# A change to a kernel

A Trainium2 kernel in Tile. Each change is traced through the code before it is run; then its result is given, and at the end why.

## The inputs

From the reference program:

~~~python
D_MODEL = 1024
BATCH = 1
SEQ = 512
DEPTH = 1
GRID_W = 64
CTX_LEN = 256
EPS = 1e-6
MLA_HEADS = 4
MLA_Q_LORA = 256
MLA_KV_LORA = 128
MLA_NOPE = 128
MLA_ROPE = 64
MLA_V = 128
MLA_WIDTH = MLA_HEADS * MLA_V
ROPE_BASE = 10000.0
ATTN_BLOCK = 128
HG_HEADS = 4
HG_K = 128
HG_V = 64
HG_WIDTH = HG_HEADS * HG_V
HG_CHUNK = 64
FN_GROUPS = 4
FN_GROUP_DIM = 64
FN_WIDTH = FN_GROUPS * FN_GROUP_DIM
MIX_WIDTH = MLA_WIDTH + HG_WIDTH + FN_WIDTH
FFN_HIDDEN = -(-8 * D_MODEL // (3 * 256)) * 256
O_CQ = 0
O_CKV = O_CQ + MLA_Q_LORA
O_KR = O_CKV + MLA_KV_LORA
O_HQ = O_KR + MLA_ROPE
O_HFF = O_HQ + HG_HEADS * HG_K
O_HFB = O_HFF + HG_HEADS * HG_K
O_HI = O_HFB + HG_HEADS * HG_K
O_HG = O_HI + HG_WIDTH
O_FN = O_HG + HG_WIDTH
IN_WIDTH = O_FN + FN_WIDTH
DEPTH_2 = 2
D_FF = 4 * D_MODEL
NORM_EPS = 1e-6
N_EVEN = (DEPTH_2 + 1) // 2
N_ODD = DEPTH_2 // 2
GDN_HEADS = 8
GDN_HEAD_DIM = 64
GDN_WIDTH = GDN_HEADS * GDN_HEAD_DIM
GDN_CONV = 4
GDN_CHUNK = 64
SC_CONV = 3
NSA_HEADS = 16
def setup_inputs(seed=0):
    out = dict(first_inputs(seed))
    for name, value in second_inputs(seed + 1).items():
        if name != "x":
            out[name + "_2"] = value
    return out
def setup_inputs(seed=0):
    import zlib
    import numpy as np
    out = dict(_drawn_inputs(seed))
    spreads = {}
    factors = {'norm1_g': 4.46,
     'q_norm_g': 8.0,
     'kv_norm_g': 8.0,
     'hg_norm_g': 7.572,
     'mix_norm_2': 38.477,
     'mlp_norm_2': 200.0,
     'final_norm_2': 190.141,
     'ev_o_norm_2': 200.0,
     'od_cmp_pos_2': 200.0,
     'norm2_g': 8.0,
     'od_cmp_k_w1_2': 23.272,
     'od_cmp_k_w2_2': 23.176,
     'od_w_in_2': 8.0,
     'od_cmp_v_w1_2': 8.0,
     'od_cmp_v_w2_2': 8.0,
     'od_w_out_2': 8.0}
    for name, (base, spread) in spreads.items():
        noise = np.random.default_rng([zlib.crc32(name.encode()), seed]).standard_normal(out[name].shape)
        drawn = base * np.exp(spread * noise) if base else spread * noise
        out[name] = jnp.asarray(drawn.astype(out[name].dtype))
    for name, factor in factors.items():
        out[name] = (out[name] * factor).astype(out[name].dtype)
    return out
~~~

## The kernel

This version passes the check below. Parts that the changes do not touch are left out, as marked.

~~~python
# ... lines 1 to 5 stand in the diff
from concourse import mybir
F32 = mybir.dt.float32
F32R = mybir.dt.float32r
U32 = mybir.dt.uint32
I32 = mybir.dt.int32
AF = mybir.ActivationFunctionType
OP = mybir.AluOpType
AX = mybir.AxisListType
PSUM = bass.MemoryType.PSUM
D = 1024
T = 512
# ... lines 17 to 42 left out
NCST = _cst_cols()
NCST2 = _cst2_cols()
TAB = ["mcos", "msin"]
class Body:
    def __init__(self, tc, I, O, dbg=None, stop=None):
        self.tc, self.nc, self.I, self.O = tc, tc.nc, I, O
        self.dbg = dbg or {}
        self.stop = stop
        self.side, self.ticks, self.done = [], 1, set()
    def pool(self, name, bufs, **k):
        return self.es.enter_context(self.tc.tile_pool(name=name, bufs=bufs, reuse_waits="tile", **k))
    def tags(self, **k):
        for n, bufs in k.items():
            self.pools[n] = self.pool(n, bufs)
    def psum(self, **k):
        for n, bufs in k.items():
            self.pools[n] = self.pool(n, bufs, space=PSUM)
    def t(self, tag, shape, dtype=F32, name=None):
        return self.pools[tag].tile(list(shape), dtype, name=name or tag, tag=tag)
    def sm(self, shape, dtype=F32, name="sm"):
        return self.psm_.tile(shape, dtype, name=name, tag="sm")
    def bank(self, shape=(128, 512), name="bk", tag="b"):
        return self.pools[tag].tile(list(shape), F32, name=name, tag=tag)
    def bank2(self, shape=(128, 1024), name="bb"):
        return self.pools["bb"].tile(list(shape), F32, name=name, tag="bb")
    def debug(self, name, ap, dst=None):
        if name in self.dbg:
            d = self.O[name] if dst is None else dst(self.O[name])
            self.nc.sync.dma_start(d, ap)
    def split(self, hi, lo, src):
        self.nc.scalar.copy(hi, src)
        self.nc.vector.tensor_tensor(lo, src, hi.bitcast(F32), OP.subtract)
    def wload(self, name, idx, kt, w, eng=None):
        nc = self.nc
        n = kt * w
        self.tick()
        raw = self.praw.tile([128, n], F32, name="raw", tag="raw")
        nc.sync.dma_start(raw, self.I[name][idx])
        hi = self.phi.tile([128, n], F32R, name="whi", tag="whi")
        lo = self.plo.tile([128, n], F32R, name="wlo", tag="wlo")
        nc.scalar.copy(hi, raw)
        (eng or nc.vector).tensor_tensor(lo, raw, hi.bitcast(F32), OP.subtract)
        return hi.rearrange("p (k w) -> p k w", k=kt), lo.rearrange("p (k w) -> p k w", k=kt)
    def tick(self):
        for _ in range(self.ticks):
            if self.side:
                self.side.pop(0)()
# ... lines 90 to 94 left out
    def fmg(self, out, W, c0, cn, h, cols=slice(None)):
        wh, wl = W
        kt = wh.shape[1]
        for k in range(kt):
            self.mm3(out, wh[:, k, c0:c0 + cn], wl[:, k, c0:c0 + cn], h[0](k)[:, cols], h[1](k)[:, cols],
                     k == 0, k == kt - 1)
            yield
    def fm(self, *a, **k):
# ... lines 103 to 109 stand in the diff
            try:
                d = next(e[1])
                e[0] = d if isinstance(d, str) else n + d
            except StopIteration:
                self.lights.remove(e)
        def force():
            light(next(e for e in self.lights if due(e, True)))
        with self.tc.manual_schedule(engines={mybir.EngineType.PE}):
            for need in heavy:
                n += 1
                for e in list(self.lights):
                    if due(e):
                        light(e)
                while need and need not in self.done:
# ... lines 124 to 135 stand in the diff
        nc = self.nc
        nc.vector.tensor_scalar(v, ss, 1.0 / n, 1e-6, op0=OP.mult, op1=OP.add)
        nc.vector.tensor_scalar(r.bitcast(I32), v.bitcast(I32), -0.5, float(0x5f3759df), op0=OP.mult, op1=OP.add)
        for _ in range(3):
            nc.vector.tensor_tensor(a, r, r, OP.mult)
# ... lines 141 to 143 left out
    def rsq_sm(self, ss, n, w):
        t = self.prs.tile([128, 3, 8], F32, name="rs", tag="rs")
        return self.rsq(ss, n, *[t[:, i, :w] for i in range(3)])
    def by_token(self, out, sq, n=1, sel=None):
        w = sq(0).shape[1] // 128
        sel = self.ones[:, 0:1] if sel is None else sel
# ... lines 150 to 154 left out
    def spread(self, out, r, D, lhs=None):
        w = r.shape[1]
        lhs = self.ones if lhs is None else lhs
        self.nc.vector.tensor_tensor(D.rearrange("p (t i) -> p t i", t=w), self.ident[:, None, :].to_broadcast([128, w, 128]),
                                     r[:, :, None].to_broadcast([128, w, 128]), OP.mult)
# ... lines 160 to 162 left out
    def vcol(self, n, i=None):
        v, (o, w) = (self.vec, VEC[n]) if n in VEC else (self.vec2, VEC2[n])
        return v[:, o:o + w] if i is None else v[:, o + i:o + i + 1]
    def phase(self):
        st = ExitStack()
        self.es = st
        return st
    def run(self):
        with ExitStack() as es:
            self.es = es
            self.pools = {}
            self.pc = self.pool("cst", 1)
# ... lines 175 to 177 left out
            self.psm_ = self.pool("sm", 12)
            self.prs = self.pool("rs", 2)
            self.tags(s=12, w=5)
            for ph in (self.block1, self.ffn1, self.gdn, self.mlp0, self.nsa, self.mlp1):
                if ph == self.ffn1:
                    self.pn = self.pool("pn", 1)
                    cst2 = self.pn.tile([128, NCST2], F32, name="cst2")
                    self.nc.sync.dma_start(cst2, self.I["cst2"])
                    self.vec2 = self.pn.tile([128, NV2], F32, name="vec2")
                    self.nc.sync.dma_start(self.vec2, self.I["vec2"])
                    self.c = lambda n: cst2[:, CST2[n][0]:CST2[n][0] + CST2[n][1]]
                with self.phase():
                    ph()
                self.es = es
                if self.stop == ph.__name__:
                    return
    def block1(self):
        self.tags(hp0=3, hp1=3, hw0=4, hw1=4, st0=3, st1=3, fc=2, V=2, o=4)
        self.p1 = self.pool("p1", 1)
        outer = self.es
        with self.phase():
            self.psum(b=2, hb0=1, hb1=1, bb=2)
            self.block1_in(self.start())
        with self.phase():
            self.psum(b=2, bb=3)
# ... lines 203 to 205 left out
    def mod_piece(self, pm, g, k, half):
        nc = self.nc
        raw = self.praw.tile([128, 1024], F32, name="raw", tag="raw")
        c = g * 2048 + half * 1024
        nc.sync.dma_start(raw, self.I["w_mod"][k * 128:(k + 1) * 128, c:c + 1024])
        for j in range(2):
            q = 32 * (2 * half + j)
            nc.tensor.matmul(pm[q:q + 32, :], self.cs[:, k, :], raw[:, j * 512:(j + 1) * 512], start=k == 0, stop=k == 7)
    def mod_turn(self, pm, g):
        nc = self.nc
        sm = self.t("w", [128, 512], name="mods")
        nc.vector.tensor_copy(sm, pm)
        pt = self.bank((128, 4, 128), name="pmt")
# ... lines 219 to 225 left out
    def start(self):
        nc, I = self.nc, self.I
        self.vec = self.pc.tile([128, NV], F32, name="vec")
        nc.sync.dma_start(self.vec, I["vec"])
        xt, ct = [self.t("s", [128, 4, 512]) for _ in range(2)], self.t("s", [128, 8, 256])
# ... lines 231 to 234 left out
        self.cs = self.p1.tile([128, 8, 32], F32, name="cs")
# ... lines 236 to 240 left out
        self.ident = c("ident")
# ... lines 242 to 277 left out
        G = self.p1.tile([128, 8, 2], F32, name="G1")
# ... lines 279 to 297 left out
    def block1_in(self, modulate_ctx):
# ... lines 299 to 302 left out
        def gates(d, blk):
            F, FC = self.t("s", [128, 4, 4, 128], name="F"), self.t("fc", [128, 2, 4, 128])
            for m in range(4):
                W = self.wload("w_in", blk + m, 8, 128)
# ... lines 307 to 312 left out
        def project(blk, h, evac):
            W = self.wload("w_in", blk, 8, 128)
            z = self.bank(name="z")
            self.fm(z, W, 0, 128, h)
            evac(z)
# ... lines 318 to 322 left out
        def token_major(blk, n, evac):
            W = [self.wload("w_tm", blk + i, 4, 256) for i in range(2)]
            for t in range(n):
                z = self.bank(name="zt")[:, :256]
                for i in range(2):
                    self.tm(z, W[i], self.hx if t < 4 else self.hc, slice((t % 4) * 128, (t % 4) * 128 + 128),
                            k0=4 * i, last=i == 1)
                evac(t, z)
        def latent():
            t = self.t("s", [128, 2, 768], name="ckv")
            self.ckv, self.kr = t[:, 0], t[:, 1]
            for m, dst in ((0, self.ckv), (1, self.kr)):
                W = self.wload("w_in", 12 + m, 8, 128)
# ... lines 336 to 394 left out
        pt = self.bank((128, 4, 128), name="kbt", tag=f"hb{d}")
        for h in range(4):
            nc.tensor.transpose(pt[:, h], KBc[:, h], self.ident)
        kt = self.t(f"hw{d}", [128, 4, 128], name="kt")
# ... lines 399 to 415 left out
        S = None
        for c in ((0, 1), (1, 0))[d]:
            S = self.hg_advance(d, KC[:, c], self.V(4 + c), Tt[:, c], S)
        F, Q = flat(F4), flat(self.Q)
# ... lines 420 to 487 left out
        cat = self.t("s", [128, 2, 2, 512], F32R, name="cat")
# ... lines 489 to 525 left out
        W = self.wload("w_fourier", 0, 2, 256)
        cat = self.t("s", [128, 2, 2, 512], F32R, name="cat")
# ... lines 528 to 539 left out
    def mla_prepare(self):
# ... lines 541 to 547 left out
        ss = self.bank2(name="ss")
# ... lines 549 to 562 left out
        KS = self.t("s", [128, 2, 768], F32R, name="KS")
        KS = [KS[:, 0], KS[:, 1]]
        self.split(KS[0], KS[1], self.kr)
        q = [lambda k: qn[:, 0, k], lambda k: qn[:, 1, k]]
        W = self.wload("w_uqr", 0, 2, 256)
        QS = self.t("s", [128, 4, 512], F32R, name="QS")
# ... lines 569 to 579 left out
        self.kvn, self.qn, self.KS, self.QS = kvn, q, KS, QS
    def mla(self):
        nc = self.nc
        kvn, q, KS, QS = self.kvn, self.qn, self.KS, self.QS
        W = self.wload("w_ukv", 0, 1, 1024)
# ... lines 585 to 592 left out
        def head(h):
            K = self.t("s", [128, 2, 768], F32R, name="KN")
# ... lines 595 to 601 left out
            QN = QNs[-1][:, h % 2]
# ... lines 603 to 607 left out
        for h in range(4):
            if h % 2 == 0:
                cat = self.t("s", [128, 2, 2, 512], F32R, name="cat")
                self.cat_at.append([cat[:, 0], cat[:, 1]])
            K, QN = nxt
# ... lines 613 to 615 left out
    def mla_head(self, h, K, KS, QN, QS, mV, ohi, olo):
        nc = self.nc
        scale = 1.0 / math.sqrt(192.0)
        for qt in range(4):
            t = slice(qt * 128, qt * 128 + 128)
            S = self.bank2(name="S")
# ... lines 622 to 628 left out
            P = self.t("hp0", [128, 768], name="P")
# ... lines 630 to 632 left out
            pt = S.rearrange("p (j t) -> p j t", j=8)
            for j in range(6):
                nc.tensor.transpose(pt[:, j], P[:, j * 128:(j + 1) * 128], self.ident)
            PT = self.t("hp1", [128, 6, 128], name="PTs")
# ... lines 637 to 641 left out
    def block1_out(self):
        nc = self.nc
        self.cat = [lambda k, i=i: (self.cat_at[k // 2][i] if k < 4 else (self.cat_hg, self.cat_fn)[k // 2 - 2][i])[:, k % 2]
                    for i in range(2)]
# ... lines 646 to 650 left out
        for m in range(8):
            W = self.wload("w_out", m, 8, 128)
# ... lines 653 to 657 left out
        ps = self.bank2(name="ss")[:, :512]
# ... lines 659 to 661 left out
        G = self.pc.tile([128, 8], F32, name="G2")
# ... lines 663 to 681 left out
    def mlp(self, groups, hidden, down, evac):
# ... lines 683 to 687 left out
        def go_down(c, hid):
            for q in range(4):
                W = self.wload(*down(c, q), 256)
# ... lines 691 to 702 left out
    def prenorm(self, k, acc):
# ... lines 704 to 706 left out
        nc.vector.scalar_tensor_tensor(self.h[1](k), x, g, self.h[0](k).bitcast(F32), op0=OP.mult, op1=OP.subtract)
        for a, s in acc:
            self.sumsq(a, x, k, 1.0 if s is None else s[:, k:k + 1])
    def nt(self, name):
        return self.pn.tile([128, 512], F32, name=name, tag=name)
    @property
    def rB(self):
        for _ in self.rB_steps():
            pass
        return self._rB
    def rB_steps(self):
        if callable(self._rB):
            yield from self._rB()
    def norm_of(self, acc):
        def f():
            ps = self.bank(name="ss")
            self.rt = self.rsq(self.by_token(ps, lambda k: acc), D, *[self.pn.tile([128, 4], F32, name=n, tag=n) for n in ("r4v", "r4", "r4a")])
            yield 5
            self._rB = self.spread_sb(ps, self.rt, "rB")
            self.done.add("rB")
        self._rB = f
    def spread_sb(self, ps, r, name):
        self.spread(ps, r, self.nt("rv"))
        t = self.nt(name)
        self.nc.scalar.copy(t, ps)
        return t
    def ffn1(self):
        nc = self.nc
        self.psum(b=2, c=4, ss=2)
        acc = [self.nt("acc"), self.nt("rv")]
        g = self.pc.tile([128, 8], F32, name="G3")
        nc.vector.tensor_tensor(g, self.vcol("fng"), self.vcol("mixn")[:, :8], OP.mult)
        groups = [[20, 21]] + [list(range(i, i + 4)) for i in range(0, 20, 4)]
        def hidden(j, hi, lo):
            z = [self.bank(name="gu", tag="c") for _ in range(2)]
            if j == groups[0][0]:
                W = [self.wload("w_gu", 2 * j + i, 8, 128) for i in range(2)]
# ... lines 744 to 746 left out
            else:
                for i in range(2):
                    self.fm(z[i], self.wload("w_gu", 2 * j + i, 8, 128), 0, 128, self.h)
# ... lines 750 to 761 left out
        def f():
            ps = self.bank(name="ss", tag="g")
            s0, s1 = self.by_token(ps, lambda k: acc[0]), self.by_token(ps[:, 4:], lambda k: acc[1])
            r = self.rsq_sm(s0, D, 4)
            v = self.sm([128, 4])
            nc.vector.tensor_tensor(v, r, r, OP.mult)
            nc.vector.tensor_tensor(v, v, s1, OP.mult)
            rB = self.rsq_sm(v, D, 4)
            nc.vector.tensor_tensor(rB, rB, r, OP.mult)
            yield 8
            self._rB = self.spread_sb(ps, rB, "rB")
            self.done.add("rB")
            yield "f2"
            ps = self.bank(name="rs", tag="g")
            self.spread(ps, r, self.t("w", [128, 512], name="rv"))
            rx = self.nt("acc")
            nc.scalar.copy(rx, ps)
            for k in range(8):
                nc.vector.scalar_tensor_tensor(self.x(k), self.x(k), self.vcol("fng", k), rx, op0=OP.mult, op1=OP.mult)
        self._rB = f
    def gdn(self):
        nc = self.nc
        self.tags(cv=2, p=8, t2=5, l=5, S=1)
        self.psum(b=2, g=3, sc=2, lv=1)
        self.pv = self.pool("vv", 1)
        self.wq, self.half, self.ke, self.cb, self.cat = [], [], [], [], []
        def heavy():
            yield from self.front_first()
            for n in "z0 z1 f1 z2 f2 z3 f3 s0 s1 s2 s3".split():
                yield from {"f": self.front, "z": self.silu_z, "s": self.short_conv}[n[0]](int(n[1]))
            self.done.add("h")
            yield "r0"
            self.cats = [lambda k, i=i: (self.cb[i] if k < 4 else self.cat[i])[:, k % 4] for i in range(2)]
            yield from self.mix_part("ev_out", self.cats)
# ... lines 796 to 812 left out
    def mix_part(self, w, c):
        for m in range(8):
            z = self.bank(name="z")
            yield from self.fmg(z, self.wload(w, m, 6, 128), 0, 128, c)
            self.nc.vector.tensor_tensor(self.x(m), self.x(m), z, OP.add)
    def mix_out(self, w, c, layer, n=1):
        nc = self.nc
        acc = self.nt("acc")
        for m in range(8):
            if m % n == 0:
                W = self.wload(*w(m))
            z = self.bank(name="z")
            self.fm(z, W, m % n * 128, 128, c)
            nc.vector.tensor_tensor(self.x(m), self.x(m), z, OP.add)
            self.debug(f"x2m_{layer}", self.x(m), lambda o: o[:, m])
            if m == 0:
                self.gains(self.vcol("mlpn")[:, 8 * layer:8 * layer + 8])
            self.prenorm(m, [(acc, None)])
        self.norm_of(acc)
    def sv(self, n, name):
        return self.pv.tile([128, n], F32, name=name, tag=name)
    def narrow(self, name, w, out, tag="b"):
        nc = self.nc
        raw = self.praw.tile([128, 8, w], F32, name="raw", tag="raw")
        nc.sync.dma_start(raw, self.I[name][0].rearrange("p (k w) -> p k w", k=8))
        W = self.phi.tile([128, 8, 2, w], F32R, name="whi", tag="whi")
        self.split(W[:, :, 0], W[:, :, 1], raw)
        z = self.bank(name="zn", tag=tag)[:2 * w]
        for k in range(8):
            for i in range(2):
                nc.tensor.matmul(z, W[:, k].rearrange("p i w -> p (i w)"), self.h[i](k), start=k + i == 0, stop=k + i == 8)
            yield 1
        yield "rB"
        t = self.t("w", [128, 512], name="nw")[:2 * w]
        nc.vector.tensor_tensor(t, z, self.rB[:2 * w], OP.mult)
        yield 2
        pt = self.bank((128, 4, 128), name="nt", tag=tag)
        for k in range(4):
            nc.tensor.transpose(pt[:, k, :2 * w], t[:, k * 128:(k + 1) * 128], self.ident[:2 * w, :2 * w])
        c = out.shape[2]
        nc.scalar.copy(out, pt[:, :, :c])
        nc.vector.tensor_tensor(out, out, pt[:, :, w:w + c], OP.add)
# ... lines 855 to 868 left out
        nc.scalar.activation(e, e, AF.Exp, scale=-1.0)
# ... lines 870 to 912 left out
    def spawn(self, g):
        self.lights.append([0, g])
# ... lines 915 to 960 left out
        def turn(src, n="tr"):
            pt = self.bank(name=n, tag="g")
            for t in range(4):
                c = slice(t * 128, t * 128 + 128)
                nc.tensor.transpose(pt[:, c], src[:, c], self.ident)
            return pt
        ss = self.sv(16, f"ss{p % 2}").rearrange("p (i c) -> p i c", i=2)
        raw = []
# ... lines 969 to 985 left out
        kb, qs, qg = [self.t("t2", [128, 512], name=n) for n in ("kb", "qs", "qg")]
# ... lines 987 to 995 left out
        pt = turn(qg)
# ... lines 997 to 1028 left out
        MC, Y, X, V = L
# ... lines 1030 to 1056 left out
        ps = self.bank((128, 16, 32), name="lv", tag="lv")
# ... lines 1058 to 1066 left out
        ps = self.bank((128, 16, 32), name="lv", tag="lv")
# ... lines 1068 to 1080 left out
    def scan(self, hf):
# ... lines 1082 to 1087 left out
        kn, U, Y, A = tok(KN), tok(VB), MT.rearrange("p b (a t i) -> p b a t i", a=2, t=4),             AT.rearrange("p b (a t i) -> p b a t i", a=2, t=4)
# ... lines 1089 to 1115 left out
        O = tok(MT)
        S = self.t("S", [128, 2, 2, 64])
        nc.gpsimd.memset(S, 0.0)
        for c in range(8):
# ... lines 1120 to 1127 left out
            if c < 7:
                su = self.bank((128, 2, 64), name="su", tag="sc")
# ... lines 1130 to 1158 left out
    def readout(self, hf):
        nc = self.nc
        O = self.half[hf][2]
        ss = self.sv(16, f"os{hf}")
# ... lines 1163 to 1171 left out
        for pr in range(2):
# ... lines 1173 to 1175 left out
            pt = self.bank(name="oT", tag="g")
# ... lines 1177 to 1205 left out
    def mlp2(self, layer, finish):
        nc = self.nc
        def hidden(j, hi, lo):
            W = self.wload("w_up", 32 * layer + j, 8, 128)
# ... lines 1210 to 1221 left out
    def mlp0(self):
        self.psum(b=2, c=5)
        acc = []
        def finish(m):
            self.debug("x2_1", self.x(m), lambda o: o[:, m])
            if m == 0:
                acc.append(self.nt("acc"))
                self.gains(self.vcol("mixn")[:, 8:])
            self.prenorm(m, [(acc[0], None)])
        self.mlp2(0, finish)
        self.norm_of(acc[0])
    def mlp1(self):
        nc = self.nc
        self.psum(b=2, c=5)
        self.tags(out=2)
        acc = []
        def finish(m):
            x = self.x(m)
            if m == 0:
                acc.append(self.nt("acc"))
            self.sumsq(acc[0], x, m)
            nc.scalar.activation(x, x, AF.Copy, scale=self.vcol("fn2", m))
        self.mlp2(1, finish)
        ss = self.bank((128, 4), name="ss")
        r = self.rsq_sm(self.by_token(ss, lambda k: acc[0]), D, 4)
        for t in range(4):
            o = self.t("out", [128, 1024])
            for i in range(2):
                pt = self.bank((128, 4, 128), name="xt", tag="c")
                for k in range(4):
                    nc.tensor.transpose(pt[:, k], self.x(4 * i + k)[:, t * 128:(t + 1) * 128], self.ident)
                d = o[:, 512 * i:512 * i + 512]
                src = pt.rearrange("p k c -> p (k c)")
                if i:
                    nc.scalar.activation(d, src, AF.Copy, scale=r[:, t:t + 1])
                else:
                    nc.vector.tensor_scalar(d, src, r[:, t:t + 1], None, op0=OP.mult)
# ... lines 1259 to 1266 stand in the diff
        self.c3 = lambda n: c3[:, CST3[n][0]:CST3[n][0] + CST3[n][1]]
# ... lines 1268 to 1364 stand in the diff
    def nsa_rope(self, x):
        nc = self.nc
        y, t = [self.t("w", [128, 512], name=n) for n in ("ry", "rt")]
        nc.vector.stream_shuffle(y, x, [i ^ 8 if i < 16 else i for i in range(32)])
        nc.gpsimd.tensor_tensor(t, x, self.tab[:, 0], OP.mult)
        nc.gpsimd.tensor_tensor(y, y, self.tab[:, 1], OP.mult)
        nc.vector.tensor_tensor(t, t, y, OP.add)
        return t
    def nsa_query(self, x):
        nc = self.nc
        t = self.nsa_rope(x)
        Q = []
        for a in range(2):
            q = self.t("qs", [128, 512], F32R, name="QS")
            r, o = slice(64 * a, 64 * a + 64), slice(64 - 64 * a, 128 - 64 * a)
            nc.scalar.copy(q[r], t[r])
            nc.vector.tensor_tensor(q[o], t[r], q[r].bitcast(F32), OP.subtract)
            Q.append(q)
# ... lines 1383 to 1395 stand in the diff
        self.KC = self.sv(128, "KC").rearrange("p (g n) -> p g n", g=4)
        self.VC = self.sv(256, "VC").rearrange("p (g d) -> p g d", g=4)
        for i in range(2):
            pm = [self.bank((128, 4, 31), name="hid", tag="S") for _ in range(2)]
            for q in range(4):
                w1 = self.praw.tile([128, 4, 256], F32, name="w1", tag="raw")
                nc.sync.dma_start(w1, self.I["w_c1"][4 * i + q].rearrange("p (k c) -> p k c", k=4))
                for k in range(4):
                    j = 4 * q + k
                    x = self.t("w", [128, 4, 31], name="blk")
# ... lines 1406 to 1496 stand in the diff
        W = W[:, order]
    K, N = W.shape
    out = []
    for k0 in range(0, K, kt * 128):
        for n0 in range(0, N, w):
            out.append(W[k0:k0 + kt * 128, n0:n0 + w].reshape(kt, 128, w).transpose(1, 0, 2).reshape(128, kt * w))
    return np.ascontiguousarray(np.stack(out))
def _constants(np):
    c, c2 = np.zeros((128, NCST), np.float32), np.zeros((128, NCST2), np.float32)
    def put(n, a):
        d, (o, w) = (c, CST[n]) if n in CST else (c2, CST2[n])
        d[:, o:o + w] = a.reshape(128, -1)
    p = np.arange(128)
    put("ident", np.eye(128))
# ... lines 1511 to 1516 left out
        same = s // (2 * b) == t // (2 * b)
# ... lines 1518 to 1532 left out
    rows, col = np.repeat(np.arange(8), 64), np.tile(np.arange(64), 8)
# ... lines 1534 to 1552 left out
    nrope = np.zeros((128, 2, 512), np.float32)
# ... lines 1554 to 1559 left out
def arrays(inp):
    import numpy as np
    g = lambda n: np.asarray(inp[n])
    fm = lambda a: np.asarray(a).reshape(-1, 128).T
    A = dict(_constants(np))
# ... lines 1565 to 1597 left out
    A["w_fourier"] = _blocks(np, g("w_fourier")[0], kt=2)
    uq = np.arange(768).reshape(4, 192)
    A["w_uqn"] = _blocks(np, g("w_uq")[0], list(uq[:, :128].ravel()), kt=2, w=512)
    A["w_uqr"] = _blocks(np, g("w_uq")[0], list(uq[:, 128:].ravel()), kt=2, w=256)
    ukv = np.arange(1024).reshape(4, 256)
    A["w_ukv"] = _blocks(np, g("w_ukv")[0], list(ukv[:, :128].ravel()) + list(ukv[:, 128:].ravel()), kt=1, w=1024)
    A["w_out"] = _blocks(np, g("w_out")[0], w=128)
    gu = np.arange(2 * FF1).reshape(2, -1, 128).transpose(1, 0, 2).ravel()
    A["w_gu"] = _blocks(np, g("w_gate_up")[0], gu, w=128)
    A["w_down"] = _blocks(np, g("w_down")[0][:2560], kt=4)
    A["w_down_t"] = _blocks(np, g("w_down")[0][2560:], kt=2)
# ... lines 1609 to 1611 left out
    A["w_ev"] = _blocks(np, w, order, w=128)
    A["w_ab"] = _blocks(np, np.concatenate([w[:, 2048:2064], np.zeros((D, 16), np.float32)], 1), w=32)
    A["w_up"] = np.concatenate([_blocks(np, a, w=128) for a in g("w_up_2")])
    A["w_down_2"] = np.concatenate([_blocks(np, a, kt=4) for a in g("w_down_2")])
    w2 = g("od_w_in_2")[0]
    n = lambda i: r(1024 + 256 * i, 256)
    A["w_od"] = _blocks(np, w2, r(0, 1024) + n(0) + n(1) + n(2) + n(4), w=128)
    A["w_nv"] = np.concatenate([_blocks(np, w2, n(i), kt=4) for i in (3, 5)])
    A["w_gl"] = _blocks(np, np.concatenate([w2[:, 2560:], np.zeros((D, 16), np.float32)], 1), w=64)
# ... lines 1621 to 1627 stand in the diff
    return {k: np.ascontiguousarray(a) for k, a in A.items()}
def kernel(**inputs):
    import concourse.bacc as bacc
    from concourse.bass_utils import run_bass_kernel_spmd
    A = arrays(inputs)
    nc = bacc.Bacc("TRN2", target_bir_lowering=False, num_devices=1)
    I = {k: nc.dram_tensor("in_" + k, a.shape, mybir.dt.from_np(a.dtype), kind="ExternalInput").ap() for k, a in A.items()}
    O = {"o": nc.dram_tensor("out_o", (T, D), F32, kind="ExternalOutput").ap()}
    with tile.TileContext(nc, schedule_with_timeline_sim=True) as tc:
        Body(tc, I, O).run()
    r = run_bass_kernel_spmd(nc, [{"in_" + k: a for k, a in A.items()}], core_ids=[0])
    return r.results[0]["out_o"].reshape(1, T, D)
~~~

## The check

Each version is built for the chip and then run in the instruction-level simulator with its race detector on. The run must end, and the outputs must be finite and agree with the reference within bounds. A version can fail by a data race, a semaphore race, a deadlock, NaN or inf, wrong values, a read of memory that it has not written, or a refusal by the build. The simulator fills memory that was never written with NaN and refuses most reads of bytes that still belong to an earlier tile. Tile gives a tile its slot at its first write; tiles of one tag take their slots in the order in which the code first writes them, while other ready work may be reordered; a deadlock over slots is found when the kernel is built.

## Change 1, to the kernel above

~~~diff
--- before.py
+++ after.py
@@ -1,5 +1,4 @@
 import math
-DELAY, NP, NPT, NQ = 2, 4, 4, 5
 from contextlib import ExitStack
 import concourse.bass as bass
 import concourse.tile as tile
@@ -103,7 +102,7 @@
         for _ in self.fmg(*a, **k):
             pass
     def weave(self, heavy, lights):
-        n, self.lights = 0, [[0, g] for g in lights]
+        n, self.lights, self.done = 0, [[0, g] for g in lights], set()
         def due(e, force=False):
             return e[0] in self.done if isinstance(e[0], str) else force or e[0] <= n
         def light(e):
@@ -124,12 +123,17 @@
                     force()
             while self.lights:
                 force()
-    def tm(self, out, W, h, rows, cols=slice(None), k0=0, last=True):
+    def tm(self, *a, **k):
+        for _ in self.tmg(*a, **k):
+            pass
+    def tmg(self, out, W, h, rows, cols=slice(None), k0=0, last=True):
         wh, wl = W
         kt = wh.shape[1]
         for k in range(kt):
             self.mm3(out, h[0](k0 + k)[:, rows], h[1](k0 + k)[:, rows], wh[:, k, cols], wl[:, k, cols],
                      k0 + k == 0, last and k == kt - 1)
+            if k % 2:
+                yield
     def parts(self, hi, lo, n):
         return [lambda k: hi[k // n][:, k % n], lambda k: lo[k // n][:, k % n]]
     def rsq(self, ss, n, v, r, a):
@@ -1259,8 +1263,8 @@
             nc.sync.dma_start(self.O["o"][t * 128:(t + 1) * 128, :], o)
     def nsa(self):
         nc = self.nc
-        self.tags(cat=3, P=NP, PT=NPT, q=2, qs=NQ, pc=1)
-        self.psum(S=5, b=2, o=1)
+        self.tags(cat=2, P=4, PT=3, q=2, qs=5, pc=2, o=2, ev=2)
+        self.psum(S=3, b=2, pt=2, ov=1)
         self.pv = self.pool("vv", 1)
         c3 = self.sv(384, "cst3")
         nc.sync.dma_start(c3, self.I["cst3"])
@@ -1268,97 +1272,164 @@
         self.mI = self.pv.tile([128, 2, 128], F32R, name="mI")
         nc.scalar.copy(self.mI[:, 0], self.ident)
         nc.scalar.copy(self.mI[:, 1], self.c3("causal"))
-        tab = self.t("s", [128, 2, 512], name="tab")
-        nc.sync.dma_start(tab, self.I["nrope"])
-        self.tab = tab
-        X = [self.t("s", [128, 4, 512], name="X2") for _ in range(2)]
-        for i in range(2):
-            for m in range(2):
-                t = self.nsa_proj(8 + 2 * i + m, None, "w", "S")
+        self.tab = self.t("s", [128, 2, 512], name="tab")
+        nc.sync.dma_start(self.tab, self.I["nrope"])
+        self.X = [self.t("s", [128, 4, 512], name="X2") for _ in range(2)]
+        self.VA = self.t("s", [128, 2, 4, 256], name="VA")
+        self.KS, self.X1, self.Q1, self.PcT, self.RG, self.cat = [], {}, {}, {}, {}, []
+        def project(p):
+            self.X1[p] = yield from self.nsa_proj(p, None, "q")
+            self.done.add(f"x{p}")
+            self.Q1[p] = self.nsa_query(self.X1[p])
+            self.done.add(f"q{p}")
+        def heavy():
+            yield from self.nsa_first()
+            self.r8 = self.nt("rv")
+            nc.vector.tensor_scalar(self.r8, self.rB, 0.125, None, op0=OP.mult)
+            yield from project(0)
+            yield from self.nsa_v(0)
+            yield from self.nsa_v(1)
+            yield from project(1)
+            for i in range(2):
+                yield from self.nsa_k(0, i)
+            for p in range(2, 6):
+                yield from project(p)
+            yield "cmp"
+            for i in range(2):
+                yield from self.nsa_k(1, i)
+            for p in range(6, 8):
+                yield from project(p)
+            self.done.add("h")
+            yield "cat5"
+            yield from self.mix_part("od_out", [lambda k, i=i: self.cat[k][:, i] for i in range(2)])
+        self.weave(heavy(), [self.nsa_gates(), self.compress(self.X), self.nsa_units()] + [self.nsa_blocks(g) for g in range(4)])
+        for k in range(8):
+            self.debug("nsa", self.cat[k][:, 0].bitcast(F32), lambda o: o[:, k])
+        self.mix_out(lambda m: ("od_out2", m // 2, 2, 256), [lambda k, i=i: self.cat[6 + k][:, i] for i in range(2)], 1, 2)
+    def nsa_first(self):
+        nc = self.nc
+        z = [self.bank(name="z", tag=t) for t in "bbSS"]
+        for i in range(4):
+            yield from self.fmg(z[i], self.wload("w_od", 8 + i, 8, 128), 0, 128, self.h)
+            if i == 0:
+                self.spawn(self.rB_steps())
+                continue
+            yield "rB"
+            for j in [0, 1] if i == 1 else [i]:
+                t = self.t("w", [128, 512], name="np")
+                nc.vector.tensor_tensor(t, z[j], self.rB, OP.mult)
                 for a in range(2):
-                    r, g = slice(64 * a, 64 * a + 64), 2 * m + a
-                    (nc.vector.tensor_copy if a else nc.scalar.copy)(X[i][:64, g], t[r])
-                    (nc.scalar.copy if a else nc.vector.tensor_copy)(X[i][64:, g, :511], t[r, 1:])
-        self.nsa_gates()
-        self.r8 = self.nt("rv")
-        nc.vector.tensor_scalar(self.r8, self.rB, 0.125, None, op0=OP.mult)
-        VA = self.VA = self.t("s", [128, 2, 4, 256], name="VA")
-        self.KS = []
-        def values(i):
-            W = [self.wload("w_nv", 2 * i + j, 4, 256) for j in range(2)]
-            for t in range(4):
-                z = self.bank(name="zv")[:, :256]
-                for j in range(2):
-                    self.tm(z, W[j], self.h, slice(t * 128, t * 128 + 128), k0=4 * j, last=j == 1)
-                nc.vector.tensor_scalar(VA[:, i, t], z, self.rt[:, t:t + 1], None, op0=OP.mult)
-        def keys(half, i):
-            if i == 0:
-                self.KS += [self.t("s", [128, 2, 2, 512], F32R, name="KS") for _ in range(2)]
-            t = self.nsa_rope(self.nsa_proj(12 + 2 * i + half, self.r8, "w"))
-            for a in range(2):
-                K = self.KS[2 * half + a]
-                r, o = slice(64 * a, 64 * a + 64), slice(64 - 64 * a, 128 - 64 * a)
-                hi, lo = K[:, 0, i], K[:, 1, i]
-                nc.scalar.copy(hi[r], t[r])
-                nc.scalar.copy(hi[o], t[r])
-                nc.vector.tensor_tensor(lo[r], t[r], hi[r].bitcast(F32), OP.subtract)
-                nc.vector.tensor_copy(lo[o], lo[r].bitcast(F32))
-        X1, Q1 = {}, {}
-        def project(p):
-            X1[p] = self.nsa_proj(p, None, "q", eng=nc.gpsimd)
-        def turn(p):
-            Q1[p] = self.nsa_query(X1[p])
-        pc = {}
-        def scores(g):
-            pc[g] = self.nsa_compressed(g, [X1[2 * g], X1[2 * g + 1]])
-        work = [[(project, 0), (turn, 0)], [(project, 1), (turn, 1)], [(values, 0)], [(keys, 0, 0)],
-                [(scores, 0), (keys, 0, 1)], [(values, 1)], [(keys, 1, 0)], [(keys, 1, 1)]]
-        for _ in self.compress(X):
-            for f, *a in work.pop(0):
-                f(*a)
-        PcT = {0: self.nsa_turned(pc[0])}
-        self.cat, O = [], {}
-        def first(g, j):
-            O[g, j] = self.bank(name="o", tag="o")
-            for a in range(2):
-                i = 2 * j + a
-                nc.tensor.matmul(O[g, j][64 * a:64 * a + 64], self.VC[32 * i:32 * i + 32, g], PcT[g][32 * i:32 * i + 32],
-                                 start=True, stop=False)
-        def last(g, j):
-            cat = self.t("cat" if g < 3 else "s", [128, 2, 2, 512], F32R, name="cat") if j == 0 else self.cats
-            self.cats = cat
-            self.cat.append(cat[:, j])
-            self.split(cat[:, j, 0], cat[:, j, 1], O.pop((g, j)))
-        def turned(g):
-            PcT[g] = self.nsa_turned(pc[g])
+                    X, r, g = self.X[j // 2], slice(64 * a, 64 * a + 64), 2 * (j % 2) + a
+                    (nc.vector.tensor_copy if a else nc.scalar.copy)(X[:64, g], t[r])
+                    (nc.scalar.copy if a else nc.vector.tensor_copy)(X[64:, g, :511], t[r, 1:])
+        self.done.add("X")
+    def nsa_v(self, i):
+        W = [self.wload("w_nv", 2 * i + j, 4, 256) for j in range(2)]
+        for t in range(4):
+            z = self.bank(name="zv")[:, :256]
+            for j in range(2):
+                yield from self.tmg(z, W[j], self.h, slice(t * 128, t * 128 + 128), k0=4 * j, last=j == 1)
+            self.nc.vector.tensor_scalar(self.VA[:, i, t], z, self.rt[:, t:t + 1], None, op0=OP.mult)
+    def nsa_k(self, half, i):
+        nc = self.nc
+        if i == 0:
+            self.KS += [self.t("s", [128, 2, 2, 512], F32R, name="KS") for _ in range(2)]
+        t = self.nsa_rope((yield from self.nsa_proj(12 + 2 * i + half, self.r8, "w")))
+        for a in range(2):
+            K = self.KS[2 * half + a]
+            r, o = slice(64 * a, 64 * a + 64), slice(64 - 64 * a, 128 - 64 * a)
+            hi, lo = K[:, 0, i], K[:, 1, i]
+            nc.scalar.copy(hi[r], t[r])
+            nc.scalar.copy(hi[o], t[r])
+            nc.vector.tensor_tensor(lo[r], t[r], hi[r].bitcast(F32), OP.subtract)
+            nc.vector.tensor_copy(lo[o], lo[r].bitcast(F32))
+        self.done.add(f"k{half}{i}")
+    def nsa_blocks(self, g):
+        for n in (f"x{2 * g + 1}", "cmp0", "gates"):
+            yield n
+        P = yield from self.nsa_compressed(g, [self.X1[2 * g], self.X1[2 * g + 1]])
+        yield 10
+        self.PcT[g] = self.nsa_turned(P)
+        self.done.add(f"b{g}")
+    def nsa_units(self):
+        nc = self.nc
         units = [(g, j, qt, a, u) for g in range(4) for j in range(2) for qt in range(4) for a in range(2)
                  for u in ([(0, 1)] if qt < 2 else [(0,), (1,)])]
-        ahead = {(0, 1): [(project, 0)], (0, 3): [(project, 1)], (1, 1): [(scores, None)], (1, 2): [(turn, 0)],
-                 (1, 3): [(turned, None), (turn, 1)]}
-        late = []
-        def finish():
-            (g, j, qt, a, u), st = late.pop(0)
-            if (qt, a) == (0, 0):
-                first(g, j)
-            self.nsa_values(g, a, qt, u, st, O[g, j])
-            if (qt, a, u) == (3, 1, (1,)):
-                last(g, j)
-        for n, (g, j, qt, a, u) in enumerate(units):
-            late.append((units[n], self.nsa_unit(g, 4 * g + 2 * j + a, qt, u, Q1[2 * g + j][a])))
-            if len(late) > DELAY:
-                finish()
-            if g < 3 and a == 1 and u[-1] == 1:
-                for f, k in ahead.get((j, qt), []):
-                    f(g + 1 if k is None else 2 * g + 2 + k)
-        while late:
-            finish()
-        for k in range(8):
-            self.debug("nsa", self.cat[k][:, 0].bitcast(F32), lambda o: o[:, k])
-        self.mix_out(lambda m: ("od_out", m, 8, 128), [lambda k, i=i: self.cat[k][:, i] for i in range(2)], 1)
+        P, PT, todo = {}, {}, []
+        def scores(n):
+            g, j, qt, a, u = units[n]
+            if (qt, a, u[0]) == (0, 0, 0):
+                self.su = self.sv(16, f"su{j}").rearrange("p (t a i) -> p t a i", t=4, a=2)
+            P[n] = self.nsa_unit(g, qt, u, self.Q1[2 * g + j][a], self.su[:, qt, a])
+            if (a, u[-1]) == (1, 1):
+                h = 4 * g + 2 * j
+                nc.vector.reciprocal(self.su[:, qt], self.su[:, qt])
+                nc.vector.tensor_tensor(self.RG[g][:, qt, 2 * j:2 * j + 2, 1:], self.su[:, qt], self.G[:, qt, h:h + 2, 1:], OP.mult)
+        def turn(n):
+            _, _, qt, a, u = units[n]
+            pt = self.bank((128, 4, 128), name="pt", tag="pt")
+            PT[n] = self.t("PT", [128, 4, 128])
+            p, m = P.pop(n), qt + 1
+            for x in range(len(u)):
+                for k in range(m):
+                    nc.tensor.transpose(pt[:, x * m + k], p[:, x, k * 128:(k + 1) * 128], self.ident)
+            nb = len(u) * m
+            (nc.vector.tensor_copy if n % 2 else nc.scalar.copy)(PT[n][:, :nb], pt[:, :nb])
+        def values(n):
+            g, j, qt, a, u = units[n]
+            if (a, u[0]) == (0, 0):
+                self.ov = self.bank((128, 2, 3, 64), name="ov", tag="ov")
+                for i in range(2):
+                    r = slice(64 * j + 32 * i, 64 * j + 32 * i + 32)
+                    nc.tensor.matmul(self.ov[:, i, 0], self.PcT[g][r, qt * 128:qt * 128 + 128], self.VC[r, g], start=True, stop=True)
+            o, p = self.ov, PT.pop(n)
+            for x, i in enumerate(u):
+                for k in range(qt + 1):
+                    nc.tensor.matmul(o[:, a, 1 + i], p[:, x * (qt + 1) + k], self.VA[:, i, k, g * 64:g * 64 + 64], start=k == 0, stop=k == qt)
+            if (a, u[-1]) == (1, 1):
+                if qt == 0:
+                    self.to = self.t("o", [128, 4, 2, 64], name="to")
+                to, t = self.to, self.t("ev", [128, 2, 3, 64])
+                nc.vector.tensor_tensor(t, o, self.RG[g][:, qt, 2 * j:2 * j + 2, :, None].to_broadcast([128, 2, 3, 64]), OP.mult)
+                nc.gpsimd.tensor_tensor(to[:, qt], t[:, :, 0], t[:, :, 1], OP.add)
+                nc.gpsimd.tensor_tensor(to[:, qt], to[:, qt], t[:, :, 2], OP.add)
+                if qt == 3:
+                    todo.append((n + 4, g, j, to))
+        def out(g, j, to):
+            if j == 0:
+                self.ct = self.t("cat" if g < 2 else "s", [128, 2, 2, 512], F32R, name="cat")
+            pt = self.bank((128, 4, 128), name="pt", tag="pt")
+            for t in range(4):
+                nc.tensor.transpose(pt[:, t], to[:, t].rearrange("p a d -> p (a d)"), self.ident)
+            c = self.ct[:, j]
+            self.cat.append(c)
+            self.split(c[:, 0], c[:, 1], pt.rearrange("p t q -> p (t q)"))
+            self.done.add(f"cat{2 * g + j}")
+        def ready(n):
+            if n < len(units):
+                g, j = units[n][:2]
+                for x in (f"k{g // 2}1", f"q{2 * g + j}", f"b{g}"):
+                    if x not in self.done:
+                        yield x
+                scores(n)
+        for n in range(3):
+            yield from ready(n)
+            yield 1
+        for n in range(len(units) + 1):
+            if n < len(units):
+                turn(n)
+            if n:
+                values(n - 1)
+            yield from ready(n + 3)
+            while todo and (todo[0][0] <= n or n == len(units)):
+                if todo[0][1] == 2 and "h" not in self.done:
+                    yield "h"
+                out(*todo.pop(0)[1:])
+            yield 1
     def nsa_proj(self, blk, r, tag, bank="b", eng=None):
         W = self.wload("w_od", blk, 8, 128, eng)
         z = self.bank(name="z", tag=bank)
-        self.fm(z, W, 0, 128, self.h)
+        yield from self.fmg(z, W, 0, 128, self.h)
         t = self.t(tag, [128, 512], name="np")
         self.nc.vector.tensor_tensor(t, z, self.rB if r is None else r, OP.mult)
         return t
@@ -1383,13 +1454,15 @@
         return Q
     def nsa_gates(self):
         nc = self.nc
+        yield 10
         G = self.sv(192, "G").rearrange("p (t c) -> p t c", t=4)
-        for _ in self.narrow("w_gl", 64, G):
-            pass
+        yield from self.narrow("w_gl", 64, G, "pt")
         nc.scalar.activation(G, G, AF.Sigmoid)
         self.G = G.rearrange("p t (h b) -> p t h b", b=3)
+        self.done.add("gates")
     def compress(self, X):
         nc = self.nc
+        yield "X"
         w2 = self.t("pc", [128, 384], name="w2")
         nc.sync.dma_start(w2, self.I["w_c2"])
         w2k, w2v = w2[:, :256].rearrange("p (k c) -> p k c", k=2), w2[:, 256:].rearrange("p (k c) -> p k c", k=2)
@@ -1406,91 +1479,72 @@
                     nc.vector.tensor_scalar(x, X[i][:, :, 2 * j:2 * j + 481:16], self.vcol("cpos", j), None, op0=OP.add)
                     for m in range(2):
                         nc.tensor.matmul(pm[m], w1[:, k, m * 128:m * 128 + 128], x, start=j == 0, stop=j == 15)
-                yield
+                    yield 1
             H = self.t("w", [128, 2, 4, 32], name="hid")
             nc.gpsimd.memset(H, 0.0)
             for m in range(2):
                 nc.scalar.activation(H[:, m, :, :31], pm[m], AF.Silu)
-            ps = self.bank((128, 4, 128), name="c2")
+            yield 3
+            ps = self.bank((128, 4, 128), name="c2", tag="pt")
             if i == 0:
                 for m in range(2):
                     nc.tensor.matmul(ps[:, 0], w2k[:, m], H[:, m].rearrange("p g n -> p (g n)"), start=m == 0, stop=m == 1)
                 nc.scalar.activation(self.KC, ps[:, 0].rearrange("p (g n) -> p g n", g=4), AF.Copy, scale=0.125)
+                self.done.add("cmp0")
             else:
                 for j in range(4):
                     for g in range(4):
                         for m in range(2):
                             nc.tensor.matmul(ps[32 * j:32 * j + 32, g, :64], H[:, m, g], w2v[:, m], start=m == 0, stop=m == 1)
                 nc.scalar.copy(self.VC, ps[:, :, :64])
+        self.done.add("cmp")
     def nsa_compressed(self, g, cur):
         nc = self.nc
         P = self.t("w", [128, 4, 4, 32], name="Pc")
         mask = lambda n, h: self.c3(n).rearrange("p (t n) -> p t n", t=4)[:, :, None, :].to_broadcast([128, 4, h, 32])
         for a in range(2):
             r = slice(64 * a, 64 * a + 64)
-            ps = self.bank((128, 4, 2, 32), name="cs")
+            ps = self.bank((128, 4, 2, 32), name="cs", tag="pt")
             for j in range(2):
                 for t in range(4):
                     nc.tensor.matmul(ps[:, t, j], cur[j][r, t * 128:(t + 1) * 128], self.KC[r, g], start=True, stop=True)
             nc.vector.tensor_tensor(P.rearrange("p t (j a) n -> p t j a n", a=2)[:, :, :, a], ps, mask("cmask", 2), OP.min)
+            yield 1
         m = self.sv(64, "cm").rearrange("p (i c) -> p i c", i=4)
+        RG = self.RG[g] = self.sv(48, f"RG{g % 2}").rearrange("p (t h b) -> p t h b", t=4, h=4)
         P3 = P.rearrange("p t h n -> p (t h) n")
-        b = lambda a: a[:, :, None].to_broadcast([128, 16, 32])
         nc.vector.tensor_reduce(m[:, 0], P3, axis=AX.X, op=OP.max, negate=True)
-        nc.vector.tensor_tensor(P3, P3, b(m[:, 0]), OP.add)
+        nc.vector.tensor_tensor(P3, P3, m[:, 0, :, None].to_broadcast([128, 16, 32]), OP.add)
         nc.scalar.activation(P3, P3, AF.Exp)
         nc.vector.tensor_tensor(P, P, mask("cvalid", 4), OP.mult)
         nc.vector.reduce_sum(m[:, 1], P3, AX.X)
         nc.vector.tensor_scalar(m[:, 1], m[:, 1], 1e-30, None, op0=OP.max)
         nc.vector.reciprocal(m[:, 2], m[:, 1])
-        t4 = lambda a: a.rearrange("p (t h) -> p t h", t=4)
-        nc.vector.tensor_tensor(t4(m[:, 3]), t4(m[:, 2]), self.G[:, :, 4 * g:4 * g + 4, 0], OP.mult)
-        nc.vector.tensor_tensor(P3, P3, b(m[:, 3]), OP.mult)
+        nc.vector.tensor_tensor(RG[:, :, :, 0], m[:, 2].rearrange("p (t h) -> p t h", t=4), self.G[:, :, 4 * g:4 * g + 4, 0], OP.mult)
         return P
     def nsa_turned(self, P):
         nc = self.nc
-        pt = self.bank((128, 4, 128), name="ct")
+        pt = self.bank((128, 4, 128), name="ct", tag="pt")
         for t in range(4):
             nc.tensor.transpose(pt[:, t], P[:, t].rearrange("p h n -> p (h n)"), self.ident)
         T = self.t("pc", [128, 512], name="PcT")
         nc.scalar.copy(T, pt.rearrange("p t q -> p (t q)"))
         return T
-    def nsa_unit(self, g, h, qt, u, Q):
+    def nsa_unit(self, g, qt, u, Q, su):
         nc = self.nc
         n, w = 128 * (qt + 1), len(u)
         t = slice(128 * qt, n)
-        m = self.sm([128, 4, 2], name="nm")
+        m = self.sm([128, 2], name="nm")
         S = self.bank((128, w, 512 // w), name="S", tag="S")
         for x, i in enumerate(u):
             for j in range(2):
                 nc.tensor.matmul(S[:, x, :n], Q[:, t], self.KS[g][:, j, i, :n], start=j == 0, stop=False)
             nc.tensor.matmul(S[:, x, t], self.mI[:, 0], self.mI[:, 1], start=False, stop=True)
-        us = slice(u[0], u[-1] + 1)
-        nc.vector.tensor_reduce(m[:, 0, us], S[:, :, :n], axis=AX.X, op=OP.max, negate=True)
+        nc.vector.tensor_reduce(m[:, :w], S[:, :, :n], axis=AX.X, op=OP.max, negate=True)
         P = self.t("P", [128, w, 512 // w])
         for x, i in enumerate(u):
-            nc.scalar.activation(P[:, x, :n], S[:, x, :n], AF.Exp, bias=m[:, 0, i:i + 1], accum_out=m[:, 1, i:i + 1])
-        nc.vector.reciprocal(m[:, 2, us], m[:, 1, us])
-        nc.vector.tensor_tensor(m[:, 3, us], m[:, 2, us], self.G[:, qt, h, 1:3][:, us], OP.mult)
-        for x, i in enumerate(u):
-            if i == 0:
-                nc.vector.tensor_scalar(P[:, x, :n], P[:, x, :n], m[:, 3, i:i + 1], None, op0=OP.mult)
-            else:
-                nc.gpsimd.tensor_tensor(P[:, x, :n], P[:, x, :n], m[:, 3, i:i + 1].to_broadcast([128, n]), OP.mult)
+            nc.scalar.activation(P[:, x, :n], S[:, x, :n], AF.Exp, bias=m[:, x:x + 1], accum_out=su[:, i:i + 1])
         return P
-    def nsa_values(self, g, a, qt, u, P, o):
-        nc = self.nc
-        pt = self.bank((128, 4, 128), name="pt")
-        PT = self.t("PT", [128, 4, 128])
-        blocks = [(x, i, k) for x, i in enumerate(u) for k in range(qt + 1)]
-        for y, (x, i, k) in enumerate(blocks):
-            nc.tensor.transpose(pt[:, y], P[:, x, k * 128:(k + 1) * 128], self.ident)
-        nb = len(blocks)
-        (nc.vector.tensor_copy if qt == 2 else nc.scalar.copy)(PT[:, :nb], pt[:, :nb])
-        r, t = slice(64 * a, 64 * a + 64), slice(128 * qt, 128 * qt + 128)
-        for y, (x, i, k) in enumerate(blocks):
-            nc.tensor.matmul(o[r, t], self.VA[:, i, k, g * 64:g * 64 + 64], PT[:, y], start=False,
-                             stop=qt == 3 and i == 1 and k == 3)
 def _blocks(np, W, order=None, kt=8, w=256):
     W = np.asarray(W)
     if order is not None:
@@ -1621,7 +1675,9 @@
     A["w_c1"] = np.concatenate([_blocks(np, g(f"od_cmp_{c}_w1_2")[0], kt=4) for c in "kv"])
     k2, v2 = (g(f"od_cmp_{c}_w2_2")[0] for c in "kv")
     A["w_c2"] = np.concatenate([_blocks(np, np.concatenate([k2, k2], 1), kt=2, w=128)[0], _blocks(np, v2, kt=2, w=64)[0]], 1)
-    A["od_out"] = _blocks(np, g("od_w_out_2")[0], w=128)
+    w = g("od_w_out_2")[0]
+    A["od_out"] = _blocks(np, w[:768], kt=6, w=128)
+    A["od_out2"] = _blocks(np, w[768:], kt=2)
     w = g("ev_w_out_2")[0]
     A["ev_out"] = _blocks(np, np.concatenate([w[512:], w[:256]]), kt=6, w=128)
     A["ev_out2"] = _blocks(np, w[256:512], kt=2)
~~~

### Trace

1. Hunks in order.
   - The constant line goes.
   - `weave` resets `self.done`.
   - `tm` becomes a wrapper over the generator `tmg`.
   - `nsa` gets new tags (cat=2, PT=3, pc=2, o=2, ev=2) and PSUM `S=3, b=2, pt=2, ov=1`. Its body becomes a heavy generator plus lights.
   - New functions: `nsa_first`, `nsa_v`, `nsa_k`, `nsa_blocks`, `nsa_units`.
   - `nsa_proj`, `nsa_gates` and `compress` become generators with yields.
   - `nsa_compressed` and `nsa_turned` move to tag `pt`, and gates move to `RG`.
   - `nsa_unit` leaves P unnormalised and sums into `su`. `nsa_values` goes.
   - `arrays` splits `od_out` into 6+2 row blocks.

2. PSUM space. 3+2+2+1 = 8 tiles. `bank` tiles are at most [128, 512] fp32 = 2 KiB. `ov` holds 2·3·64 = 384 fp32 = 1536 bytes, inside one bank. Eight banks fit exactly.

3. `weave` and `done`. Without the reset, the names `"h"` and `"rB"` left by `gdn` would satisfy the new waits at once. With `set()` they start empty, so `yield "rB"` in `nsa_first` really waits until `self.done.add("rB")` runs inside `norm_of`'s `f`. Is `_rB` still callable at that point? `mlp0` ends with `self.norm_of(acc[0])`, which sets `self._rB = f`, and the next phase is `nsa`. So yes: `f` has not run when `nsa` starts.

4. First trips of `nsa_first`. `z = [self.bank(name="z", tag=t) for t in "bbSS"]` makes z[0] and z[1] tag `b`, z[2] and z[3] tag `S`. A slot is taken at first write.
   - Trip i=0: `fmg(z[0], ...)` issues `mm3` for k=0..7, one yield each. z[0] takes `b` slot 0 at k=0. The other lights do nothing that writes `b`: gates sit at `yield 10`, compress at `"X"`, units at `"k01"`, blocks at `"x1"` and the like.
   - After k=7 the generator resumes: `self.spawn(self.rB_steps())` appends `[0, g]`, then `continue`.
   - Trip i=1: `fmg(z[1], ...)` runs `mm3` for k=0 before its first yield. z[1] takes `b` slot 1.
   - Only then does the weave loop regain control, find the spawned light due (`0 <= n`) and run it.

5. What does that light write first? `f` starts with `ps = self.bank(name="ss")`. The signature is `bank(self, shape=(128, 512), name="bk", tag="b")`, so ps is a third tile of tag `b`, with `b=2`. Its first write is in `self.by_token(ps, ...)`. The body of `by_token` is partly left out, but `rsq` takes its result as the sum, and `spread_sb(ps, ...)` copies from the same tile. So ps must be written before `rB` exists.

6. Can a `b` slot come free before that write? The readers of z[0] and z[1] are one line: `nc.vector.tensor_tensor(t, z[j], self.rB, OP.mult)`, for `j in [0, 1]` when i == 1. It stands after `yield "rB"`. Its operand `self.rB` is the tile filled by `self.nc.scalar.copy(t, ps)`. So:
   - ps needs the release of z[0] or z[1];
   - each release needs its multiply;
   - each multiply needs rB;
   - rB needs ps.

   The cycle is closed over data, not only over issue order.

7. Could reordering escape it? Tiles of one tag are first written in the code's order: z[0], z[1], ps. The PE is also under `manual_schedule(engines={mybir.EngineType.PE})`, so the matmuls keep the woven order. Putting ps before z[1] would need the light to run between the spawn and the k=0 product of trip 1. No yield lies between `self.spawn` and that product: `continue` goes straight to `fmg`, whose first yield follows its `mm3`. Nor can an earlier reader of `self.rB` have run `f`: `narrow` reads it only after its own `yield "rB"`, and `self.r8` is computed after `nsa_first`.

8. Contrast with the earlier phase. `ffn1`'s own `f`, which serves `gdn`, asks for `self.bank(name="ss", tag="g")`, a tag with three slots apart from `b`. `norm_of` has no such tag and the diff leaves it alone. The old `nsa` first met rB with its projection in tag `S` (`nsa_proj(8 + 2 * i + m, None, "w", "S")`), so ps found `b` empty. The move of z[0] and z[1] to tag `b`, both held until rB, is what makes the tag full.

9. Row tiles in `values`. For i=0,1 the stationary operand is `self.PcT[g][r, ...]` with r starting at 64j and 64j+32, and both products write `self.ov[:, i, 0]`, the same bank on all 128 partitions. The Trainium skill's PSUM page says two TensorE writes from different row tiles into one bank × quadrant can collide, raising an error or giving wrong sums. The removed `first` put its two on partitions 0–63 and 64–127, different quadrants. This is a real hazard on the chip, but it is met only in a kernel that has been built.

10. Accumulation in `ov`. Each group `o[:, a, 1 + i]` runs k=0..qt without another start inside it. A later `start` clears bits of the bank, but finished columns keep their data. Groups do not interleave, so the sums hold.

11. `nsa_unit` and `su`. `su` has 16 columns viewed as t=4, a=2, i=2. Both i columns are written by `accum_out` before the reciprocal at `(a, u[-1]) == (1, 1)`. For qt=2 that is after u=(0,) and (1,) of both a. No column is unwritten.

12. GpSimd operands: `to` and `t` are SBUF tiles, and `ov` is read by VectorE only. `od_out` uses 768 rows = 6 blocks, matching `mix_part`'s `wload(w, m, 6, 128)`. `od_out2` gives 2·256 = 512 columns per block, matching `("od_out2", m // 2, 2, 256)`. These agree.

13. Weighing. The slot cycle on tag `b` at the opening of the phase holds on every schedule and is found when the kernel is built, ahead of any simulated access. The row-tile collision in `ov` ranks second. What is unseen (the rest of `by_token` and `spread`) could only matter if ps were not written, which the printed uses rule out. The forecast is a deadlock over the two `b` slots among z[0], z[1] and ss.

Verdict before the run: it deadlocks (chance of passing: 5 in 100).

### Result

The version deadlocked.

~~~text
DeadlockException: Deadlock detected!
Tile ss_12960 (needed by I-12961, InstMatmult from kernel.py::157) is waiting for a slot of tag 'b' of pool 'b' (bufs=2); all of that tag's slots are held by z_12917, z_12918.
Tile whi_13040 (needed by I-13042, InstTensorCopy from kernel.py::82) is waiting for a slot of tag 'whi' (without tag= or offset=, a tile's tag is its name) of pool 'whi' (bufs=2); all of that tag's slots are held by whi_12953, whi_12988.
Tile w1_13140 (needed by I-13141, InstDMACopy from kernel.py::1475) is waiting for a slot of tag 'raw' of pool 'raw' (bufs=3); all of that tag's slots are held by raw_13038, raw_13086, raw_13124.
If the tiles on a line above must be live at the same time, raise bufs= for their tag or give some of them another tag.
  line 1692, in kernel: with tile.TileContext(nc, schedule_with_timeline_sim=True) as tc:
~~~

## Trying a fix

Steps 4 to 6 found this fault: ss_12960, first written by I-12961, needs a slot of tag 'b' (bufs=2), but z_12917 and z_12918 wait for rB with both. The lines for whi_13040 and w1_13140 likely follow from it. Moving z[1] to tag S leaves ss a slot.

~~~diff
--- before.py
+++ after.py
@@ -1309,5 +1309,5 @@
     def nsa_first(self):
         nc = self.nc
-        z = [self.bank(name="z", tag=t) for t in "bbSS"]
+        z = [self.bank(name="z", tag=t) for t in "bSSS"]
         for i in range(4):
             yield from self.fmg(z[i], self.wload("w_od", 8 + i, 8, 128), 0, 128, self.h)
~~~

With one z in b, ss takes the other b slot and rB can be made, which releases z[0] and z[1]. The other three z tiles fill exactly S=3. No other S tile is written before "X": compress waits for that name and the units for k01. PSUM stays at 8 banks. The remaining risk is a hidden second fault, such as the tight s, qs, q or pc slots later in the weave; counts of the woven steps suggest that they free in time. Chance of passing: 80 in 100.

The patched version failed with a data race.

~~~text
PsumBankConflict: PSUM bank conflict (core 0): PE WRITE(ov_13863) and the earlier PE WRITE(ov_13863) both use PSUM bank 7, partitions 0-31, and nothing orders them: the earlier instruction is PE instruction #9073 and engine PE is only synchronized with PE instructions through #9047. PSUM collision: two Tensor Engine matmuls from different row tiles (stationary operands at SBUF partitions 0 and 32, tiling mode 32x128) write the same PSUM bank quadrant (partitions 0-127 and 0-127) without ordering. The PE array runs different row tiles of one tiling mode concurrently; on trn2 this is NRT error 1004 (PSUM_COLLISION) at 4 or more fp32 columns per matmul and silently wrong sums at 1-2 columns. Order the two with a semaphore wait, or put them on different banks. (neuron-cc's scheduler fences such pairs, in a pass concourse does not run; Tile serializes the accesses to each PSUM bank.)
[cut]
~~~

### A second try, on top of the first

The first fault is gone: the kernel builds, and a race that it hid shows, the one step 9 found. The message names two PE writes of ov_13863 in bank 7, from stationary rows at partitions 0 and 32, with PE synchronized only through #9047. The loop over i in values issues both products, from PcT[g][r], with nothing between them. Both outputs span all 128 partitions, and Tile leaves these two TensorE writes of one tile's bank to queue order. A repair has to put a semaphore wait or a bank between them. PSUM has no ninth bank, so ov becomes one tile per head a: with ov=1, the second head's first write waits for VectorE's read of the first. RG for both heads is traced by then, since scores run three units ahead.

~~~diff
--- before.py
+++ after.py
@@ -1378,21 +1378,20 @@
         def values(n):
             g, j, qt, a, u = units[n]
-            if (a, u[0]) == (0, 0):
-                self.ov = self.bank((128, 2, 3, 64), name="ov", tag="ov")
-                for i in range(2):
-                    r = slice(64 * j + 32 * i, 64 * j + 32 * i + 32)
-                    nc.tensor.matmul(self.ov[:, i, 0], self.PcT[g][r, qt * 128:qt * 128 + 128], self.VC[r, g], start=True, stop=True)
+            if u[0] == 0:
+                self.ov = self.bank((128, 3, 64), name="ov", tag="ov")
+                r = slice(64 * j + 32 * a, 64 * j + 32 * a + 32)
+                nc.tensor.matmul(self.ov[:, 0], self.PcT[g][r, qt * 128:qt * 128 + 128], self.VC[r, g], start=True, stop=True)
             o, p = self.ov, PT.pop(n)
             for x, i in enumerate(u):
                 for k in range(qt + 1):
-                    nc.tensor.matmul(o[:, a, 1 + i], p[:, x * (qt + 1) + k], self.VA[:, i, k, g * 64:g * 64 + 64], start=k == 0, stop=k == qt)
-            if (a, u[-1]) == (1, 1):
-                if qt == 0:
+                    nc.tensor.matmul(o[:, 1 + i], p[:, x * (qt + 1) + k], self.VA[:, i, k, g * 64:g * 64 + 64], start=k == 0, stop=k == qt)
+            if u[-1] == 1:
+                if (qt, a) == (0, 0):
                     self.to = self.t("o", [128, 4, 2, 64], name="to")
-                to, t = self.to, self.t("ev", [128, 2, 3, 64])
-                nc.vector.tensor_tensor(t, o, self.RG[g][:, qt, 2 * j:2 * j + 2, :, None].to_broadcast([128, 2, 3, 64]), OP.mult)
-                nc.gpsimd.tensor_tensor(to[:, qt], t[:, :, 0], t[:, :, 1], OP.add)
-                nc.gpsimd.tensor_tensor(to[:, qt], to[:, qt], t[:, :, 2], OP.add)
-                if qt == 3:
+                to, t = self.to, self.t("ev", [128, 3, 64])
+                nc.vector.tensor_tensor(t, o, self.RG[g][:, qt, 2 * j + a, :, None].to_broadcast([128, 3, 64]), OP.mult)
+                nc.gpsimd.tensor_tensor(to[:, qt, a], t[:, 0], t[:, 1], OP.add)
+                nc.gpsimd.tensor_tensor(to[:, qt, a], to[:, qt, a], t[:, 2], OP.add)
+                if (qt, a) == (3, 1):
                     todo.append((n + 4, g, j, to))
         def out(g, j, to):
~~~

Each ov tile now takes one 32-row product, and the next tile's product waits for the read that frees the only slot. After the last unit n of head a=0, scores are traced through n+3, which includes the other head's last unit, so RG is written before its read. The bank holds 192 columns and ev tiles shrink. A slot cycle is unlikely, since that read needs only earlier PE work. A later race or wrong values behind this one remains the risk. Chance of passing: 83 in 100.

The patched version passed the check.

The run confirms both patches together, though not on a chip; the first alone had already built. They cure both faults. The second gives up one joint read of two heads and makes the second head's products wait for the first's read. "A repair has to put a semaphore wait or a bank between them" is false: different quadrants serve too, as in the removed `first`. Giving the `ss` tile of `norm_of` another tag for the `nsa` phase might also mend the deadlock. `norm_of` also serves the mlp phases, whose PSUM tags differ.

## Why change 1 failed

When all slots of its tag are held, a tile waits until one is released; the message states it. The old kernel had the same line in `norm_of`, but its first projections used tag `S`, which left `b` free. The second rule comes from the race message and the Trainium skill's PSUM page: writes from different row tiles of one tiling mode into one bank and quadrant need an order between them. The removed `first` avoided that by using different quadrants.

On a chip. The build stops while the instructions are being ordered, so no program exists and nothing reaches a chip.

The trace in hindsight. The forecast was right. Steps 4 to 7 decided it, and the message confirms the holders and the waiter in tag `b`. One detail of step 1 is false, without effect on the verdict: `compress` did not become a generator, since the diff shows its old bare `yield` and the old `nsa` ran `for _ in self.compress(X)`. Step 5 rested partly on the left-out body of `by_token`; the message settles that a matmul needs `ss`. Step 9 found the second fault, which showed as soon as the kernel could be built. The patched version does not have that pair: each `ov` tile takes one 32-row product.

To carry over. When a change holds several PSUM tiles until a value arrives, check which tag the helper that makes that value allocates from, and count that tag's slots in the order of first writes. After a deadlock is cured, look again at hazards that only a built kernel can meet, such as two row tiles of one tiling mode writing one bank and quadrant with no order between them.
